# A change to a kernel

A Trainium2 kernel in raw Bass. Each change is traced through the code before it is run; then its result is given, and at the end why.

## The inputs

From the reference program:

~~~python
D_MODEL = 1024
BATCH = 1
SEQ = 2048
DEPTH = 1
CHUNK = 64
N_META = 16
HEAD_DIM = 64
N_Q_HEADS = 16
N_KV_HEADS = 2
Q_PER_KV = N_Q_HEADS // N_KV_HEADS
ATTN_WIDTH = N_Q_HEADS * HEAD_DIM
KV_WIDTH = N_KV_HEADS * HEAD_DIM
WINDOW = 128
WINDOW_CHUNKS = WINDOW // CHUNK
ROT_DIM = HEAD_DIM // 4
ROPE_THETA = 500000.0
POOL_WINDOWS = (2, 4, 8, 16)
N_POOL_GROUPS = len(POOL_WINDOWS)
POOL_WIDTH = D_MODEL
POOL_GROUP_DIM = POOL_WIDTH // N_POOL_GROUPS
MIX_WIDTH = ATTN_WIDTH + POOL_WIDTH
SPLIT_SIZES = (ATTN_WIDTH, KV_WIDTH, KV_WIDTH, ATTN_WIDTH, POOL_WIDTH, POOL_WIDTH)
IN_WIDTH = sum(SPLIT_SIZES)
SPLIT_POINTS = tuple(int(s) for s in np.cumsum(SPLIT_SIZES)[:-1])
EPS = 1e-6
NEG_INF = -1e30
kernel_name = "hymba_swa_sink_pool_hybrid"
_drawn_inputs = setup_inputs
def setup_inputs(seed: int = 0) -> dict:
    key = jax.random.key(seed)
    ks = jax.random.split(key, 9)
    f32 = jnp.float32
    x = jax.random.normal(ks[0], (BATCH, SEQ, D_MODEL), f32)
    meta_tokens = jax.random.normal(ks[1], (N_META, D_MODEL), f32)
    norm_gain = 1.0 + 0.02 * jax.random.normal(ks[2], (DEPTH, D_MODEL), f32)
    w_in = jax.random.normal(ks[3], (DEPTH, D_MODEL, IN_WIDTH), f32) * (D_MODEL ** -0.5)
    attn_sinks = jax.random.normal(ks[4], (DEPTH, N_Q_HEADS), f32)
    w_pool = jax.random.normal(ks[5], (DEPTH, N_POOL_GROUPS, POOL_GROUP_DIM, POOL_GROUP_DIM), f32) * (POOL_GROUP_DIM ** -0.5)
    pool_scale = 1.0 + 0.1 * jax.random.normal(ks[6], (DEPTH, POOL_WIDTH), f32)
    w_out = jax.random.normal(ks[7], (DEPTH, MIX_WIDTH, D_MODEL), f32) * (MIX_WIDTH ** -0.5)
    final_norm_gain = 1.0 + 0.02 * jax.random.normal(ks[8], (D_MODEL,), f32)
    return {"x": x, "meta_tokens": meta_tokens, "norm_gain": norm_gain, "w_in": w_in,
            "attn_sinks": attn_sinks, "w_pool": w_pool, "pool_scale": pool_scale,
            "w_out": w_out, "final_norm_gain": final_norm_gain}
def setup_inputs(seed=0):
    import zlib
    import numpy as np
    out = dict(_drawn_inputs(seed))
    spreads = {}
    factors = {'meta_tokens': 2.77, 'norm_gain': 5.472, 'attn_sinks': 8.0, 'final_norm_gain': 2.996}
    for name, (base, spread) in spreads.items():
        noise = np.random.default_rng([zlib.crc32(name.encode()), seed]).standard_normal(out[name].shape)
        drawn = base * np.exp(spread * noise) if base else spread * noise
        out[name] = jnp.asarray(drawn.astype(out[name].dtype))
    for name, factor in factors.items():
        out[name] = (out[name] * factor).astype(out[name].dtype)
    return out
~~~

## The kernel

This version passes the check below. Parts that the changes do not touch are left out, as marked.

~~~python
from contextlib import ExitStack
import numpy as np
import concourse.bass as bass
from concourse import mybir
F32 = mybir.dt.float32
F32R = mybir.dt.float32r
ACT = mybir.ActivationFunctionType
ALU = mybir.AluOpType
AXX = mybir.AxisListType.X
P = 128
D = 1024
KT = D // P
SEQ = 2048
META = 16
CH = 64
HD = 64
HALVES = 2
TOK = SEQ // HALVES
NTT = TOK // P
NCH = TOK // CH
TB = 512
NTB = TOK // TB
HT = 8
PT = 8
NG = 4
KEYS = META + 2 * CH
KPITCH = KEYS + META
# ... lines 28 to 34 stand in the diff
GROUP_BLOCKS = 4
B_BLOCKS = NG * GROUP_BLOCKS
PRODUCTS = 7
C_STEPS = PRODUCTS * KT
C_BLOCKS = C_STEPS // 2
C_MID = PRODUCTS * (KT - 1)
TG = 2
TPG = NTT // TG
C_ADDS = PRODUCTS * TPG
PAIR0 = 3
NPROD = PRODUCTS * (HT - PAIR0)
# ... lines 46 to 55 left out
def build(nc, x, meta, wa, wu, wb, wp, wq, gain_n, gain_f, consts, ident_d, rot, rot_meta, out):
# ... lines 57 to 62 left out
    with ctx:
# ... lines 64 to 73 left out
        zh, zh_at = place("zh", [P, NTT, KT, P], F32R)
        zl, zl_at = place("zl", [P, NTT, KT, P], F32R)
        rows_in = [at(offset + 4 * TPG * D, name, [P, TPG, NTB, TB]) for name, offset in (("rows0", zh_at), ("rows1", zl_at))]
# ... lines 77 to 80 left out
        cuh = at(cu_at, "cuh", [P, 4, D], F32R)
        cul = at(cu_at + 16 * D, "cul", [P, 4, D], F32R)
        curaw = at(cu_at + 32 * D, "curaw", [P, 4, D])
# ... lines 84 to 87 left out
        rows = [[rows_in[0][:, t, :, :] for t in range(TPG)], [gates[:, NTB * t:NTB * (t + 1), 0:TB] for t in range(TPG)]]
        gainf1 = gates[:, HT - NTB:HT, TB:2 * TB]
# ... lines 90 to 100 left out
        junk = at(pool_at + 12288, "junk", [P, D])
# ... lines 102 to 109 left out
        xr = at(r_at, "xr", [P, 4, D])
        s4h, s4l = (at(r_at + 8 * D * i, name, [P, 4, 4, P], F32R) for i, name in enumerate(("s4h", "s4l")))
        s1f, s4f = (at(r_at + 8 * D * i, name, [P, 4, 4, P]) for i, name in enumerate(("s1f", "s4f")))
# ... lines 113 to 119 left out
        vtok, vtok_at = place("vtok", [P, NTT, P])
        gainf = at(vtok_at, "gainf", [P, D])
# ... lines 122 to 131 left out
        stat, _ = place("stat", [P, 72])
# ... lines 133 to 139 left out
        sinks, pscale = cst[:, 10:18], cst[:, 18:26]
        wh, wl = wsplit[:, :, 0, :], wsplit[:, :, 1, :]
        mx, negm, sarg, esink = (stat[:, 8 * i:8 * i + 8] for i in range(4))
        den, dsum, rden, pgate = (stat[:, 8 * i:8 * i + 8] for i in range(4, 8))
        f_ss, f_sd, f_rs = (stat[:, 8 * i:8 * i + 4] for i in range(3))
# ... lines 145 to 150 stand in the diff
        PTB, PTM = (SPARE, OB), PB[0]
        def sem(name):
            return ctx.enter_context(nc.semaphore(name))
        x_last, x_part = sem("x_last"), sem("x_part")
        ident_in = sem("ident_in")
# ... lines 156 to 158 left out
        gf_in = sem("gf_in")
# ... lines 160 to 164 left out
        out_last = sem("out_last")
# ... lines 166 to 182 left out
        vw_in = sem("vw_in")
        u_in, u_sum, u_pool, u_halo = (sem("u_" + n) for n in ("in", "sum", "pool", "halo"))
        gs_hi, gs_lo, gs_first = sem("gs_hi"), sem("gs_lo"), sem("gs_first")
        c_done, h_add, r_copy = sem("c_done"), sem("h_add"), sem("r_copy")
        t_in, t_step, wt_out = sem("t_in"), sem("t_step"), sem("wt_out")
# ... lines 188 to 199 stand in the diff
        ta_step, ta_in, ta_out = sem("ta_step"), {i: sem(f"ta_in{i}") for i in range(HT - 3, HT + 1)}, {i: sem(f"ta_out{i}") for i in range(HT - 3, HT + 1)}
        ws_in = [sem(f"ws_in{i}") for i in range(2)]
        za_out, za_back = sem("za_out"), sem("za_back")
        g_out, g_back = sem("g_out"), sem("g_back")
        q_sum, q_hi, q_lo = sem("q_sum"), sem("q_hi"), sem("q_lo")
# ... lines 205 to 213 left out
        def quarter(z, tokens, rows):
            return z[:, 4 * tokens:4 * tokens + 4, 4 * rows:4 * rows + 4, :]
# ... lines 216 to 239 left out
        def queries(j, half):
            return qk[:, half * NCH // 2:(half + 1) * NCH // 2, 1 + j, :]
# ... lines 242 to 249 left out
        ANEW = [True, True, False, True, False, False, False]
        def c_bank(p, t):
            return ps[:, BANK[p] + t, :]
        def step_done(eng, h, s):
# ... lines 254 to 256 left out
            else:
                eng.wait_ge(c_done, C_ADDS * h + TPG * (p + 1))
# ... lines 259 to 274 left out
        def slot_free(eng, h, pos, after_a=False):
            if isinstance(pos, int) and pos == 2:
                eng.wait_ge(pb_done[0], USES * h + 2)
            elif not isinstance(pos, int) or pos > 2:
                eng.wait_ge(pb_done[1], USES * h + pos - 1 - (SKIP if after_a else 0))
            elif h > 0:
# ... lines 281 to 288 left out
        def _(sp):
            def load(b, slot, src, size=1024, slot_first=False):
                if not slot_first:
                    sp.wait_ge(w_lo, b - 1)
                sp.dma_start(wraw[:, slot, 0:size], src).then_inc(w_in[slot], 16)
            def load_pool(g):
# ... lines 295 to 300 stand in the diff
                        sp.wait_ge(cu_lo, i - 3)
                    sp.dma_start(curaw[:, i % 4, :], wu[g, ct]).then_inc(cu_in[i % 4], 16)
            load_pool(0)
            load_pool(1)
            for t in range(2):
                sp.dma_start(xr[:, t, :], x[0, t]).then_inc(x_first[t], 16)
            sp.dma_start(gainn[:, :], gain_n).then_inc(gn_first, 16)
            load_pool(2)
            load_pool(3)
            for t in range(2, 4):
                sp.dma_start(xr[:, t, :], x[0, t]).then_inc(x_first[t], 16)
            load(0, 0, wa[0], slot_first=True)
            load(1, 1, wa[1], slot_first=True)
            for h in range(HALVES):
# ... lines 315 to 317 left out
                def gates_out(j):
                    sp.wait_ge(pb_free[0], FREES * h + j + 1 + CREDIT)
                    sp.wait_ge(pb_free[1], FREES * h + j + 1 + CREDIT)
                    sp.dma_start(gd[j], gstage[:, :]).then_inc(g_out, 16)
# ... lines 322 to 325 left out
                def gates_back(c):
                    cols = slice(4 * CH * c, 4 * CH * (c + 1))
                    sp.dma_start(gates[:, 0:HT - 1, cols], gd[:, :, cols].rearrange("j p t -> p j t")).then_inc(g_back, 16)
                for i in range(1, 1 + PAIR0):
# ... lines 330 to 333 left out
                    if i == 1:
                        sp.wait_ge(z_hi, NTT * (h + 1))
                        sp.wait_ge(z_lo, NTT * (h + 1))
                        for part, z in enumerate((zh, zl)):
                            sp.dma_start(za[part].rearrange("p t (k c) -> p t k c", c=P), quarter(z, 1, 0).bitcast(F32)).then_inc(za_out, 16)
                for b in range(NBLK):
                    sp.wait_ge(w_lo, block_s(h, b) - 1)
                    for half, (jj, prod) in enumerate(STREAM[2 * b:2 * b + 2]):
                        if prod > 3:
                            sums_out(sp, jj)
                        sp.dma_start(wraw[:, b % 2, half * TB:half * TB + TB], weight_of(PAIR0 + jj, prod)).then_inc(ws_in[b % 2], 16)
                    gates_behind(b)
                if h == 0:
                    composed(sp)
# ... lines 348 to 350 left out
                sp.wait_ge(g_out, 16 * (HT - 1) * (h + 1))
                sp.wait_ge(x_done, NPROD * h + place_of(HT - 1, 6) + 1)
                gates_back(0)
                sp.wait_ge(x_done, NPROD * h + place_of(HT - 1, 5) + 1)
                for part, z in enumerate((zh, zl)):
                    sp.dma_start(quarter(z, 1, 0).bitcast(F32), za[part].rearrange("p t (k c) -> p t k c", c=P)).then_inc(za_back, 16)
# ... lines 357 to 361 left out
                with sp.Fori(1, NG) as g:
                    for r in range(2):
                        load(block_b(h, g, r), r, wc[g, r])
                    for r in range(2):
                        load(block_b(h, g, 2 + r), r, wb[g, r])
                for p, (_, w_src) in enumerate(FACTORS):
                    if h == 0 and p == 2:
                        sp.wait_ge(wt_out, 16 * 2 * KT)
# ... lines 370 to 383 stand in the diff
            gp = nc.gpsimd
            gp.memset(warm[:, :].bitcast(F32), 0.0).then_inc(zero_r, 1)
            gp.dma_start(ident[:, :], ident_d).then_inc(ident_in, 16)
            gp.dma_start(cst[:, :], consts).then_inc(const_in, 16)
            gp.dma_start(rotm[:, :, :], rot_meta).then_inc(const_in, 16)
            gp.dma_start(meta_rows[:, :], meta).then_inc(meta_in, 16)
            gp.memset(kw[:, :], 0.0).then_inc(s_done, CREDIT)
            gp.memset(vw[:, 0, :], 0.0).then_inc(o_gate, CREDIT)
            gp.memset(vw[:, 1, :], 0.0).then_inc(o_done, CREDIT)
            def load_tables(h):
                gp.dma_start(cos_t[:, :], rot[h, 0]).then_inc(rot_tab, 16)
                gp.dma_start(sin_t[:, :], rot[h, 1]).then_inc(rot_tab, 16)
            def store_row(h, tg, t):
                pool.wait_ge(f_out, NTT * h + TPG * tg + t + 1)
                gp.dma_start(out[h, TPG * (1 - tg) + t].rearrange("p (b n) -> p b n", n=TB), rows[tg][t]).then_inc(out_done[tg], 16)
            def store_product(g):
                pool.wait_ge(cm_sb, 2 * g + 2)
                for dt in range(2):
                    gp.dma_start(wc[g, dt], cout[:, g % 2, dt, :]).then_inc(wc_out[g % 2], 16)
            def load_rows(h, t):
                pool.wait_ge(z_t, NTT * h + t - 4 + 1)
                gp.dma_start(xr[:, t - 4, :], x[h, t]).then_inc(x_in[t - 4], 16)
            FIRST, EARLY = 4, 2
            def weights_in(i):
# ... lines 408 to 410 left out
                for tile in range(2):
                    gp.dma_start(qk[:, NCH // 2 * tile:NCH // 2 * (tile + 1), slot, :],
                                 chunks(wa[2 + 2 * (PAIR0 + i // 2) + tile])[:, i % 2:NCH:2, :]).then_inc(ta_in[slot], 16)
            def weights_sum(i):
# ... lines 415 to 417 left out
                for k, (o, a, b) in enumerate(((b11, b12, b11), (b12, b22, b12), (b22, b22, b11), (b21, b21, b22))):
                    gp.tensor_tensor(o, a, b, ALU.subtract).then_inc(ta_step, 1)
                    pool.wait_ge(ta_step, 4 * i + k + 1)
                gp.dma_start(chunks(wat[i // 2].rearrange("p q n -> p (q n)"))[:, i % 2:2 * NCH:2, :], qk[:, :, slot, :]).then_inc(ta_out[slot], 16)
# ... lines 422 to 424 left out
            for h in range(HALVES):
# ... lines 426 to 450 left out
                if h == 0:
# ... lines 452 to 462 left out
                    for kv in range(2):
                        last = gp.tensor_tensor(vmm[:, META * kv:META * kv + META], vm[:, :], cst[:, kv:kv + 1].to_broadcast([P, META]), ALU.mult)
# ... lines 465 to 477 left out
                def quarters_in(i):
                    if i > 0:
                        pool.wait_ge(wt_out, 16 * i)
                    cols = slice(i % 4 * TB // 2, (i % 4 + 1) * TB // 2)
                    gp.dma_start(tq[:, :, :], wq[:, i // 4, :, cols].rearrange("q p n -> p q n")).then_inc(t_in, 16)
                def quarters_sum(i):
                    b11, b12, b21, b22 = (tq[:, q, :] for q in range(4))
                    pool.wait_ge(t_in, 16 * (i + 1))
                    for k, (o, a, b) in enumerate(((b11, b12, b11), (b12, b22, b12), (b22, b22, b11), (b21, b21, b22))):
                        gp.tensor_tensor(o, a, b, ALU.subtract).then_inc(t_step, 1)
                        pool.wait_ge(t_step, 4 * i + k + 1)
                    cols = slice(i % 4 * TB // 2, (i % 4 + 1) * TB // 2)
                    gp.dma_start(wt[:, i // 4, :, cols].rearrange("q p n -> p q n"), tq[:, :, :]).then_inc(wt_out, 16)
                pool.wait_ge(rot_done, (1 + HT) * (h + 1))
                gp.memset(ubuf[:, 0:PRE - META], 0.0).then_inc(u_halo, 1)
# ... lines 493 to 508 left out
                gp.tensor_tensor(gsl_first[:, :], gates[:, 0, 0:TB], gsh[:, 0, :].bitcast(F32), ALU.subtract).then_inc(gs_first, 1)
# ... lines 510 to 512 left out
                gp.dma_start(gainf[:, :], gain_f).then_inc(gf_in, 16)
                if h + 1 < HALVES:
                    gp.dma_start(gainn[:, :], gain_n).then_inc(gn_in, 16)
                    pool.wait_ge(p_gate, PT * (h + 1))
                    load_tables(h + 1)
                for tg in (1, 0):
                    for t in range(TPG):
                        gp.dma_start(rows_in[tg][:, t, :, :], x[h, TPG * (1 - tg) + t].rearrange("p (b n) -> p b n", n=TB)).then_inc(res_in[tg], 16)
                if h + 1 < HALVES:
                    pool.wait_ge(c_used, C_MID * h + 1)
                    pool.wait_ge(wt_out, 16 * 2 * KT)
                    for t in range(TPG):
# ... lines 525 to 530 stand in the diff
                pool.wait_ge(out_done[tg], 16 * TPG * (HALVES - tg))
        @block.scalar
        def _(act):
            sc = nc.scalar
            def split_hi(h, pos, slot, size=1024, after_a=False):
                if isinstance(pos, tuple):
# ... lines 537 to 542 left out
                sc.activation(wh[:, slot, 0:size], wraw[:, slot, 0:size], ACT.Copy).then_inc(w_hi, 1)
            def square(src, junk, acc):
                return sc.activation(junk, src, ACT.Square, scale=1.0 / 32.0, accum_out=acc)
            def z_head(h, t):
# ... lines 547 to 550 left out
                square(xr[:, t % 4, :], junk[:, :], ssq[:, t % 4:t % 4 + 1]).then_inc(z_ssq, 1)
                act.wait_ge(z_ssq, NTT * h + t + 1)
                sc.activation(std[:, t % 4:t % 4 + 1], ssq[:, t % 4:t % 4 + 1], ACT.Sqrt, bias=epst).then_inc(z_std, 1)
            def z_tail(h, t):
                act.wait_ge(z_t, NTT * h + t + 1)
                sc.activation(zh[:, t, :, :].rearrange("p k t -> p (k t)"),
                              ps[:, z_bank(h, t):z_bank(h, t) + 2, :].rearrange("p b n -> p (b n)"), ACT.Copy).then_inc(z_hi, 1)
            def final_stats(h, t, spill=junk[:, :].rearrange("p (b n) -> p b n", n=TB)):
                k = NTT * h + t
                tg, i = divmod(t, TPG)
                act.wait_ge(h_add, C_ADDS * h + TPG * (5 + tg) + i + 1)
                src, bias = rows[tg][i], epst
                if tg > 0:
                    act.wait_ge(f_bias, h + 1)
                    src, spill, bias = src[:, 1, :], spill[:, 1, :], f_b1[:, i:i + 1]
                square(src, spill, f_ss[:, t % 4:t % 4 + 1]).then_inc(f_ssq, 1)
                act.wait_ge(f_ssq, k + 1)
                sc.activation(f_sd[:, t % 4:t % 4 + 1], f_ss[:, t % 4:t % 4 + 1], ACT.Sqrt, bias=bias).then_inc(f_std, 1)
            def copy_meta(count):
# ... lines 570 to 575 stand in the diff
                        act.wait_ge(cm_done, 2 * (g - 1))
                    act.wait_ge(cu_in[i % 4], 16 * (i // 4 + 1))
                    sc.activation(cuh[:, i % 4, :], curaw[:, i % 4, :], ACT.Copy).then_inc(cu_hi, 1)
            def copy_product(g, parts=range(2)):
                if g >= 2:
                    act.wait_ge(wc_out[g % 2], 16 * 2 * (g // 2))
                for part in parts:
                    act.wait_ge(cm_done, 2 * g + part + 1)
                    sc.activation(cout[:, g % 2, :, part * TB:part * TB + TB].rearrange("p d (k c) -> p k d c", c=P),
                                  ps[:, 2 * part:2 * part + 2, :].rearrange("p b (j d c) -> p (b j) d c", d=2, c=P),
                                  ACT.Copy).then_inc(cm_sb, 1)
            for h in range(HALVES):
                if h == 0:
                    act.wait_ge(eps_r, 1)
                    sc.activation(f_sd[:, 3:4], epst, ACT.Sqrt)
# ... lines 591 to 613 left out
                def to_rotary(h, a, r):
                    for tb in range(NTB):
# ... lines 616 to 618 left out
                        i = sc.activation(rotsrc[:, tb * TB:tb * TB + TB], ps[:, PB[tb], :], ACT.Copy)
# ... lines 620 to 694 left out
                for q, (jj, prod) in enumerate(STREAM):
                    j = PAIR0 + jj
                    if prod in (7, 1, 6):
# ... lines 698 to 700 left out
                        there = z_keep(j) if prod == 7 else queries(j, 0 if prod == 1 else 1)
# ... lines 702 to 704 left out
                    if prod in (5, 3):
# ... lines 706 to 715 left out
                        src = gate_tile_at(h, j)[:, tb * TB:tb * TB + TB] if prod == 5 or j + 1 == HT else s_bank(j, prod)
# ... lines 717 to 722 left out
                def exponents(n):
                    act.wait_ge(s_negm, n + 1)
                    for kv in range(2):
                        for u in range(4):
                            i = sc.activation(probs[:, u, kv * KEYS:kv * KEYS + KEYS], score_tile(u, kv), ACT.Exp,
                                              bias=negm[:, 4 * kv + u:4 * kv + u + 1], scale=SCALE,
                                              accum_out=den[:, 4 * kv + u:4 * kv + u + 1])
# ... lines 730 to 736 left out
                def attend_group(g, last):
                    for sub in range(4):
# ... lines 739 to 762 left out
                        for kv in range(2):
                            sc.activation(pt[:, kv, :], ps[:, PTB[kv], :], ACT.Copy).then_inc(pt_hi, 1)
                        for u in range(4):
                            i = sc.activation(ptm[0:32, u * P:u * P + P], ps[32 * u:32 * u + 32, PTM, 0:P], ACT.Copy)
                        i.then_inc(pt_hi, 1)
                        act.wait_ge(pt_hi, 4 * n + 3)
                        sc.activation(ptm[64:96, :], ptm[0:32, :].bitcast(F32), ACT.Copy).then_inc(pt_hi, 1)
                        copy_out(1)
                        if not (last and sub == 3):
# ... lines 772 to 776 left out
                def gated_hi(s):
# ... lines 778 to 782 left out
                    sc.activation(gsh[:, s % 4, :], FACTORS[p][0][:, k, :], ACT.Copy).then_inc(gs_hi, 1)
# ... lines 784 to 788 left out
                for s in range(C_STEPS):
# ... lines 790 to 792 left out
                    elif s % 2 == 0 and h + 1 < HALVES:
# ... lines 794 to 797 left out
                    if p == 4 and k % 2 == 1:
                        t = k // 2
                        act.wait_ge(h_add, C_ADDS * h + TPG + t + 1)
                        act.wait_ge(sum4, KT * h + NTB * t + 1)
                        act.wait_ge(gs_lo, (C_STEPS - 1) * h + 2 * KT + NTB * t)
                        sc.activation(rows[1][t][:, 0, :], rows_in[1][:, t, 0, :], ACT.Copy).then_inc(r_copy, 1)
                        square(rows_in[1][:, t, 0, :], junk[:, 0:TB], f_s1[:, t:t + 1]).then_inc(f_early, 1)
                        act.wait_ge(f_early, TPG * h + t + 1)
                    if p == 5 and k < 4 and h + 1 < HALVES:
# ... lines 807 to 814 stand in the diff
            def split_lo(b, slot, size=1024):
                dve.wait_ge(w_hi, b + 1)
                ve.tensor_tensor(wl[:, slot, 0:size], wraw[:, slot, 0:size], wh[:, slot, 0:size].bitcast(F32), ALU.subtract).then_inc(w_lo, 1)
            def hold():
                ve.memset(small[:, 13:14], 0.0)
# ... lines 820 to 822 left out
            def z_head(h, t):
                i = t % 4
                dve.wait_ge(z_std, NTT * h + t + 1)
                ve.reciprocal(rstd[:, i:i + 1], std[:, i:i + 1]).then_inc(z_rstd, 1)
                dve.wait_ge(z_rstd, NTT * h + t + 1)
                ve.scalar_tensor_tensor(xr[:, i, :], xr[:, i, :], rstd[:, i:i + 1], gainn[:, :], ALU.mult, ALU.mult).then_inc(z_norm, 1)
            def z_tail(h, t):
                dve.wait_ge(z_hi, NTT * h + t + 1)
                ve.tensor_tensor(zl[:, t, :, :].rearrange("p k t -> p (k t)"),
                                 ps[:, z_bank(h, t):z_bank(h, t) + 2, :].rearrange("p b n -> p (b n)"),
                                 zh[:, t, :, :].rearrange("p k t -> p (k t)").bitcast(F32), ALU.subtract).then_inc(z_lo, 1)
            def final_rows(h, t, parts=(slice(0, NTB),)):
                k = NTT * h + t
                i = t % 4
                dve.wait_ge(f_std, k + 1)
                ve.reciprocal(f_rs[:, i:i + 1], f_sd[:, i:i + 1]).then_inc(f_rstd, 1)
                dve.wait_ge(f_rstd, k + 1)
                row = rows[t // TPG][t % TPG]
                gain = (gainf[:, :].rearrange("p (b n) -> p b n", n=TB), gainf1)[t // TPG]
                if t == TPG:
                    dve.wait_ge(gf_in, 32 * (h + 1))
                for part in parts:
                    ve.scalar_tensor_tensor(row[:, part, :], row[:, part, :], f_rs[:, i:i + 1], gain[:, part, :], ALU.mult, ALU.mult).then_inc(f_out, 1)
            def map_split(g):
                if g >= 2:
                    dve.wait_ge(cm_done, 2 * (g - 1))
                dve.wait_ge(cp_in[g % 2], 16 * (g // 2 + 1))
                ve.tensor_copy(cph[:, g % 2, :], cpraw[:, g % 2, :]).then_inc(cp_hi, 1)
# ... lines 851 to 856 stand in the diff
                    ve.tensor_tensor(cul[:, i % 4, :], curaw[:, i % 4, :], cuh[:, i % 4, :].bitcast(F32), ALU.subtract).then_inc(cu_lo, 1)
            map_split(0)
            turned_lo(0)
            map_split(1)
            turned_lo(1)
# ... lines 862 to 875 left out
            for h in range(HALVES):
# ... lines 877 to 880 left out
                def swap(r):
# ... lines 882 to 885 left out
                    ve.tensor_tensor(swapped[:, :], swapped[:, :], sin_t[:, :], ALU.mult).then_inc(rot_sin, 1)
                def times_cos(r):
                    dve.wait_ge(rot_sw, r + 1)
                    ve.tensor_tensor(rotsrc[:, :], rotsrc[:, :], cos_t[:, :], ALU.mult).then_inc(rot_cos, 1)
                def rotate(r, dst):
# ... lines 891 to 893 left out
                    ve.tensor_tensor(dst, rotsrc[:, :].rearrange("p (c t) -> p c t", t=CH),
                                     swapped[:, :].rearrange("p (c t) -> p c t", t=CH), ALU.add).then_inc(rot_done, 1)
                def meta_sum(dst, count):
                    dve.wait_ge(m_done, count + 1)
                    ve.tensor_reduce(dst, ps[:, SPARE, 2 * P:2 * P + 2 * META].rearrange("p (l t) -> p t l", l=2), AXX, ALU.add).then_inc(m_ev, 1)
                def silu(dst, use, count, tb):
                    dve.wait_ge(tanh_r, count)
                    ve.scalar_tensor_tensor(dst, wsum[:, tb * TB:tb * TB + TB], 1.0, ps[:, PB[tb], :], ALU.add, ALU.mult).then_inc(pb_free[tb], 1)
# ... lines 902 to 988 left out
                for q, (jj, prod) in enumerate(STREAM):
                    j = PAIR0 + jj
                    r = (1 + HT) * h + 1 + j
                    if prod in (2, 4):
                        half = prod // 4
# ... lines 994 to 1111 left out
                def add_rows(p, t):
                    dve.wait_ge(c_done, C_ADDS * h + TPG * p + t + 1)
                    for tg, dh in GOES[p]:
                        there = rows_in[tg][:, t, dh, :]
                        ve.tensor_tensor(rows[1][t][:, 1, :] if p == 6 else there, c_bank(p, t), there, ALU.add).then_inc(h_add, 1)
                gated_lo(2)
                for s in range(C_STEPS):
                    b = s // 2 + 1
                    if s % 2 == 0 and (b < C_BLOCKS or h + 1 < HALVES):
# ... lines 1121 to 1124 left out
                    if p == 0:
# ... lines 1126 to 1129 left out
                        ve.tensor_tensor(asum[:, k, :], gate_half[2][:, k, :], gate_half[3][:, k, :], ALU.add).then_inc(sum1, 1)
                        dve.wait_ge(sum1, KT * h + k + 1)
                        ve.tensor_tensor(gate_half[2][:, k, :], gate_half[0][:, k, :], gate_half[2][:, k, :], ALU.subtract).then_inc(sum3, 1)
                    if p == 1 and k == 0:
                        dve.wait_ge(gs_first, h + 1)
                    if p == 1:
                        dve.wait_ge(sum3, KT * h + k + 1)
                        ve.tensor_tensor(gate_half[0][:, k, :], asum[:, k, :], gate_half[0][:, k, :], ALU.subtract).then_inc(sum2, 1)
                    if p == 3:
                        if k == 0:
                            dve.wait_ge(sum2, KT * (h + 1))
                        ve.tensor_tensor(gate_half[1][:, k, :], gate_half[1][:, k, :], gate_half[0][:, k, :], ALU.subtract).then_inc(sum4, 1)
# ... lines 1142 to 1146 left out
                    if p == 5 and k < 4 and h + 1 < HALVES:
# ... lines 1148 to 1150 left out
                    if p == 6 and k == 2:
                        dve.wait_ge(f_early, TPG * (h + 1))
                        dve.wait_ge(r_copy, TPG * (h + 1))
                        ve.tensor_tensor(f_b1, f_s1, epst.to_broadcast([P, TPG]), ALU.add).then_inc(f_bias, 1)
                    if p == 6 and 2 <= k < 2 + TPG:
# ... lines 1156 to 1166 stand in the diff
            def rhs_z(z, tb, k):
                return z[:, tb * (TB // P):(tb + 1) * (TB // P), k, :]
            def project_k0():
                pe.wait_ge(w_hi, block_a(h, 0) + 1)
                for pair in range(2):
                    cols = slice(2 * P * pair, 2 * P * (pair + 1))
                    pe.wait_ge(z_hi, NTT * h + 2 * pair + 2)
                    for k in range(KT):
                        te.matmul(ps[:, 0, cols], wh[:, 0, k * P:k * P + P], zh[:, 2 * pair:2 * pair + 2, k, :], start=pair == 0 and k == 0, stop=False)
                pe.wait_ge(w_lo, block_a(h, 0) + 1)
                for k in range(KT):
                    te.matmul(ps[:, 0, :], wl[:, 0, k * P:k * P + P], rhs_z(zh, 0, k), start=False, stop=False)
                pe.wait_ge(z_lo, NTT * h + 4)
                for k in range(KT):
                    last = te.matmul(ps[:, 0, :], wh[:, 0, k * P:k * P + P], rhs_z(zl, 0, k), start=False, stop=k == KT - 1)
                last.then_inc(pb_done[0], 1)
            def project(slot, tb, k0, k1, bank=None):
                bank = tb if bank is None else bank
                for k in range(k0, k1):
                    w_h, w_l = wh[:, slot, k * P:k * P + P], wl[:, slot, k * P:k * P + P]
                    te.matmul(ps[:, PB[bank], :], w_h, rhs_z(zh, tb, k), start=k == 0, stop=False)
                    te.matmul(ps[:, PB[bank], :], w_h, rhs_z(zl, tb, k), start=False, stop=False)
                    last = te.matmul(ps[:, PB[bank], :], w_l, rhs_z(zh, tb, k), start=False, stop=k == KT - 1)
                if k1 == KT:
                    last.then_inc(pb_done[bank], 1)
                return last
            def project_meta(slot):
                for k in range(KT):
                    last = te.matmul(ps[0:2 * META, SPARE, 0:2 * P], zm[:, k, :, :].rearrange("p l t -> p (l t)"),
                                     wsplit[:, slot, :, k * P:k * P + P], start=k == 0, stop=k == KT - 1)
                last.then_inc(m_prod, 1)
            def turn_meta(count):
                pe.wait_ge(m_sb, count + 1)
                for l in range(2):
                    last = te.matmul(ps[:, SPARE, 2 * P:2 * P + 2 * META], mprod[0:2 * META, l * P:l * P + P],
                                     ident[0:2 * META, 0:2 * META], start=l == 0, stop=l == 1)
                last.then_inc(m_done, 1)
            def z_transpose(h, t):
                pe.wait_ge(z_norm, NTT * h + t + 1)
                if h == 0 and t in (2, 3):
                    pe.wait_ge(z_lo, t - 1)
                elif t == 6:
                    pe.wait_ge(rot_in, 2 * (1 + HT) * h + 1)
                elif t > 3:
                    pe.wait_ge(z_lo, NTT * h + t - 2)
                    if h == 0:
                        pe.wait_ge(cm_sb, 2 * NG)
                    elif t < 6:
                        pe.wait_ge(z_lo, NTT * h + t - 1)
                elif t == 3:
                    pe.wait_ge(z_lo, NTT * h + 1)
                elif h > 0:
                    pe.wait_ge(h_add, C_ADDS * h - (TPG if t < 2 else 0))
                for k in range(KT):
                    last = te.transpose(ps[:, z_bank(h, t) + k // 4, (k % 4) * P:(k % 4) * P + P], xr[:, t % 4, k * P:k * P + P], ident[:, :])
                last.then_inc(z_t, 1)
            pe.wait_ge(zero_r, 1)
            with pe.Fori(0, WARM // 4):
                for _ in range(4):
                    te.matmul(ps[:, SPARE, 0:KPITCH], warm[:, 0:P], warm[:, :], start=True, stop=True)
            pe.wait_ge(ident_in, 16)
            def product(g):
                pe.wait_ge(cp_lo, g + 1)
                for part in range(2):
                    if g > 0:
# ... lines 1232 to 1238 stand in the diff
                            u_h, u_l = (w[:, i % 4, k * P:k * P + P] for w in (cuh, cul))
                            po = ps[:, k // 2, k % 2 * 2 * P:(k % 2 + 1) * 2 * P]
                            te.matmul(po, u_h, m_h, start=ct == 0 and k % 2 == 0, stop=False)
                            te.matmul(po, u_h, m_l, start=False, stop=False)
                            last = te.matmul(po, u_l, m_h, start=False, stop=ct == 1 and k % 2 == 1)
                    last.then_inc(cm_done, 1)
            for h in range(HALVES):
# ... lines 1246 to 1255 left out
                else:
                    for t in range(4):
                        z_transpose(h, t)
                    pe.wait_ge(h_add, C_ADDS * h)
# ... lines 1260 to 1264 left out
                pe.wait_ge(z_lo, NTT * h + 1)
# ... lines 1266 to 1272 left out
                pe.wait_ge(z_lo, NTT * (h + 1))
                project(0, 1, 0, 4, bank=0)
                if h == 0:
                    pe.wait_ge(zm_step, 4)
                    for k in range(KT):
                        last = te.transpose(ps[:, SPARE, k * META:k * META + META], meta_rows[:, k * P:k * P + P], ident[0:META, 0:META])
                    last.then_inc(zm_step, 1)
# ... lines 1280 to 1298 left out
                for m in range(NTT):
                    last = te.transpose(ps[:, m // 4, (m % 4) * P:(m % 4) * P + P], wsum[:, m * P:m * P + P], ident[:, :])
# ... lines 1301 to 1319 left out
                for q, (jj, prod) in enumerate(STREAM):
# ... lines 1321 to 1338 left out
                    for k in range(4):
                        at_w = (q % 2 * 4 + k) * P
                        w_h, w_l = wh[:, q // 2 % 2, at_w:at_w + P], wl[:, q // 2 % 2, at_w:at_w + P]
                        te.matmul(bank, w_h, z_h[:, :, k, :], start=anew and k == 0, stop=False, skip_group_check=True)
                        te.matmul(bank, w_h, z_l[:, :, k, :], start=False, stop=False, skip_group_check=True)
                        last = te.matmul(bank, w_l, z_h[:, :, k, :], start=False, stop=k == 3, skip_group_check=True)
# ... lines 1345 to 1348 left out
                def scores(n, c):
                    pe.wait_ge(ks_in, n + 1)
                    for u in range(4):
                        for kv in range(2):
                            rows_kv = slice(kv * HD, kv * HD + HD)
                            window = slice(META * (1 - kv), META * (1 - kv) + KEYS)
                            last = te.matmul(score_tile(u, kv), qk[rows_kv, c, 1 + 2 * u:3 + 2 * u, :].rearrange("p j t -> p (j t)"),
# ... lines 1356 to 1359 left out
                def attend_group(g, last_group):
                    for sub in range(4):
# ... lines 1362 to 1391 left out
                        def transposes(kv):
                            for u in range(4):
                                last = te.transpose(ps[:, PTB[kv], u * P:u * P + P], probs[:, u, kv * KPITCH:kv * KPITCH + 2 * CH], ident[:, :])
                            return last
# ... lines 1396 to 1402 left out
                        te.transpose(ps[:, PTM, 0:P], pmeta[:, :, :, :].rearrange("p u k t -> p (u k t)"), ident[:, :])
# ... lines 1404 to 1413 left out
                        for kv in range(2):
                            te.matmul(ps[kv * HD:kv * HD + HD, OB, :], vw[:, kv, :], pt[:, kv, :], start=True, stop=False)
                        if very_last:
                            project(slot, 1, KT - 1, KT)
                        pe.wait_ge(pt_lo, n + 1)
# ... lines 1419 to 1427 stand in the diff
                    else:
                        pe.wait_ge(gs_lo, (C_STEPS - 1) * h + s)
                    for t in ts:
                        if k == 0 and p == 1 and t == 0:
                            pe.wait_ge(o_gate, NCH * (h + 1) + CREDIT)
                        elif k == 0 and p == 1 and t == PB[0] - BANK[1]:
                            for tb in range(NTB):
                                pe.wait_ge(pb_free[tb], FREES * (h + 1) + CREDIT)
                        elif k == 0 and p > 1:
                            pe.wait_ge(h_add, C_ADDS * h + TPG * (p - 2) + t + 1)
# ... lines 1438 to 1446 stand in the diff
                        last.then_inc(c_used, 1)
# ... lines 1448 to 1457 stand in the diff
    inv = (np.float32(500000.0) ** (-np.arange(half, dtype=np.float32) * np.float32(2.0 / (HD // 4)))).astype(np.float32)
    ang = np.arange(META + SEQ, dtype=np.float32)[None, :] * inv[:, None]
    cos, sin = np.cos(ang).astype(np.float32), np.sin(ang).astype(np.float32)
    c = np.ones((HD, META + SEQ), np.float32)
    s = np.zeros((HD, META + SEQ), np.float32)
    c[0:half], c[half:2 * half] = cos, cos
    s[0:half], s[half:2 * half] = -sin, sin
    return np.concatenate([c, c]), np.concatenate([s, s])
def kernel(x, meta_tokens, norm_gain, w_in, attn_sinks, w_pool, pool_scale, w_out, final_norm_gain):
# ... lines 1467 to 1473 left out
    def tiles(cols):
        t = w[:, np.stack(cols)]
        return np.ascontiguousarray(t.reshape(KT, P, len(cols), P).transpose(2, 1, 0, 3).reshape(len(cols), P, KT * P))
    cols = [np.arange(k0, k0 + P), np.arange(v0, v0 + P)]
    for j in range(HT):
        cols += [q0 + pairs[j], g0 + pairs[j]]
    wa = tiles(cols)
    cols = []
    for g in range(NG):
        cols += [np.arange(p0 + (2 * g + i) * P, p0 + (2 * g + i + 1) * P) for i in range(2)]
    wb = tiles(cols).reshape(NG, 2, P, KT * P)
    wu = np.ascontiguousarray(w[:, u0:p0].T.reshape(NG, 2, P, D))
    wp = np.ascontiguousarray(np.asarray(w_pool)[0].reshape(NG, 2, P, 2 * P).transpose(0, 2, 1, 3).reshape(NG, P, 4 * P))
    rows = np.concatenate(pairs + [HT * P + np.arange(PT * P)])
    wq = np.asarray(w_out)[0][rows].reshape(2, KT // 2, 2, P, 2, TB).transpose(0, 4, 1, 3, 2, 5).reshape(4, KT // 2, P, 2 * TB)
# ... lines 1489 to 1520 left out
~~~

## The check

Each version is built for the chip and then run in the instruction-level simulator with its race detector on. The run must end, and the outputs must be finite and agree with the reference within bounds. A version can fail by a data race, a semaphore race, a deadlock, NaN or inf, wrong values, a read of memory that it has not written, or a refusal by the build. The simulator fills memory that was never written with NaN and refuses most reads of bytes that still belong to an earlier tile. The race detector takes semaphore waits and drains, with what follows from them, as order. Queue order serves between TensorE's matmuls and transposes, except in the row-tile case below; on another engine it does not order a compute instruction's write after an earlier compute instruction's read, whatever the distance. It also counts as data races, when nothing orders them, two engines on one PSUM bank and 32-partition quadrant, reads included; two matmuls from different row tiles of one tiling mode into one bank and quadrant; and two Pool instructions in which different Q7 cores both read or both write the same 16 partitions, the cores being counted from each operand's start partition. A wait on an engine's compute instruction covers its earlier compute instructions. Most reads of SBUF or PSUM bytes last written under another tensor's name are refused, padding included.

## Change 1, to the kernel above

~~~diff
--- before.py
+++ after.py
@@ -28,7 +28,7 @@
 META0 = 2 * CH
 EPS = 1e-6
 SOFTMAX_STEPS = 5
-WARM = 28
+WARM = 20
 SCALE = HD ** -0.5
 PRE = 32
 A_TILES = 2 + 2 * HT
@@ -145,6 +145,7 @@
         ssq, std, rstd = small[:, 0:4], small[:, 4:8], small[:, 8:12]
         epst = small[:, 12:13]
         f_s1, f_b1 = stat[:, 4:8], stat[:, 12:16]
+        f_p1 = stat[:, 24:25]
         nsinks = stat[:, 64:72]
         ps = ctx.enter_context(nc.psum_tensor("ps", [P, 8, TB], F32))
         OB, SPARE, PB = 4, 5, (6, 7)
@@ -188,12 +189,15 @@
         sum1, sum2, sum3, sum4 = (sem(f"sum{i}") for i in range(1, 5))
         f_ssq, f_std, f_rstd, f_out = sem("f_ssq"), sem("f_std"), sem("f_rstd"), sem("f_out")
         f_early, f_bias = sem("f_early"), sem("f_bias")
+        f_part, f_gain, f_last = sem("f_part"), sem("f_gain"), sem("f_last")
         zero_r = sem("zero_r")
         eps_r = sem("eps_r")
         psc_r = sem("psc_r")
         cu_in = [sem(f"cu_in{i}") for i in range(4)]
         cp_in = [sem(f"cp_in{i}") for i in range(2)]
         cu_hi, cu_lo, cp_hi, cp_lo = sem("cu_hi"), sem("cu_lo"), sem("cp_hi"), sem("cp_lo")
+        cu_first = [sem(f"cu_first{i}") for i in range(2)]
+        cu_first_hi, cu_first_lo = sem("cu_first_hi"), sem("cu_first_lo")
         cm_done, cm_sb = sem("cm_done"), sem("cm_sb")
         wc_out = [sem(f"wc_out{i}") for i in range(2)]
         p_gate = sem("p_gate")
@@ -295,6 +299,12 @@
                 if g >= 2:
                     sp.wait_ge(cp_lo, g - 1)
                 sp.dma_start(cpraw[:, g % 2, :], wp[g]).then_inc(cp_in[g % 2], 16)
+                if g == 0:
+                    for ct in range(2):
+                        sp.dma_start(curaw[:, ct, 0:D // 2], wu[0, ct][:, 0:D // 2]).then_inc(cu_first[ct], 16)
+                    for ct in range(2):
+                        sp.dma_start(curaw[:, ct, D // 2:D], wu[0, ct][:, D // 2:D]).then_inc(cu_in[ct], 16)
+                    return
                 for ct in range(2):
                     i = 2 * g + ct
                     if i >= 4:
@@ -370,14 +380,16 @@
                     for i in range(KT // 2):
                         load(block_c(h, KT // 2 * p + i), i % 2, w_src[i])
             for t in range(TPG):
-                sp.wait_ge(f_out, NTT * (HALVES - 1) + TPG + t + 1)
+                if t + 1 < TPG:
+                    sp.wait_ge(f_out, NTT * (HALVES - 1) + TPG + t + 1)
                 there = out[HALVES - 1, t].rearrange("p (b n) -> p b n", n=TB)
                 if t + 1 < TPG:
                     sp.dma_start(there, rows[1][t]).then_inc(out_last, 16)
                 else:
+                    sp.wait_ge(f_out, NTT * HALVES)
+                    sp.dma_start(there[:, 1, :], rows[1][t][:, 1, :]).then_inc(out_last, 16)
+                    sp.wait_ge(f_last, 1)
                     sp.dma_start(there[:, 0, :], rows[1][t][:, 0, :]).then_inc(out_last, 16)
-                    sp.wait_ge(f_out, NTT * HALVES + 1)
-                    sp.dma_start(there[:, 1, :], rows[1][t][:, 1, :]).then_inc(out_last, 16)
             sp.wait_ge(out_last, 16 * (TPG + 1))
         @block.gpsimd
         def _(pool):
@@ -525,6 +537,10 @@
                         gp.dma_start(xr[:, t, :], x[h + 1, t]).then_inc(x_in[t], 16)
                 pool.wait_ge(gs_lo, (C_STEPS - 1) * h + 4 * KT - 1)
                 gp.dma_start(gainf1, gain_f.rearrange("p (b n) -> p b n", n=TB)).then_inc(gf_in, 16)
+                if h + 1 == HALVES:
+                    pool.wait_ge(f_bias, HALVES)
+                    pool.wait_ge(gf_in, 32 * HALVES)
+                    gp.tensor_tensor(rows[1][TPG - 1][:, 0, :], rows[1][TPG - 1][:, 0, :], gainf1[:, 0, :], ALU.mult).then_inc(f_gain, 1)
                 for t in range(TPG):
                     store_row(h, 0, t)
             for tg in range(TG):
@@ -570,6 +586,14 @@
                 act.wait_ge(m_prod, count + 1)
                 sc.activation(mprod[0:2 * META, :], ps[0:2 * META, SPARE, 0:2 * P], ACT.Copy).then_inc(m_sb, 1)
             def turned_hi(g):
+                if g == 0:
+                    for ct in range(2):
+                        act.wait_ge(cu_first[ct], 16)
+                        sc.activation(cuh[:, ct, 0:D // 2], curaw[:, ct, 0:D // 2], ACT.Copy).then_inc(cu_first_hi, 1)
+                    for ct in range(2):
+                        act.wait_ge(cu_in[ct], 16)
+                        sc.activation(cuh[:, ct, D // 2:D], curaw[:, ct, D // 2:D], ACT.Copy).then_inc(cu_hi, 1)
+                    return
                 for ct in range(2):
                     i = 2 * g + ct
                     if i >= 4:
@@ -807,8 +831,21 @@
                         z_head(h + 1, k)
                     if p == 6 and 1 <= k < 1 + TPG:
                         final_stats(h, k - 1)
-            for t in range(TPG, NTT):
+            for t in range(TPG, NTT - 1):
                 final_stats(HALVES - 1, t)
+            src, spill = rows[1][TPG - 1][:, 1, :], junk[:, TB:2 * TB]
+            act.wait_ge(h_add, C_ADDS * HALVES)
+            sc.activation(spill[:, 0:TB // 2], src[:, 0:TB // 2], ACT.Square, scale=1.0 / 32.0, accum_out=f_p1).then_inc(f_ssq, 1)
+            act.wait_ge(f_ssq, NTT * HALVES)
+            sc.activation(f_p1, f_p1, ACT.Identity, bias=f_b1[:, 3:4]).then_inc(f_part, 1)
+            act.wait_ge(h_add, C_ADDS * HALVES + 1)
+            sc.activation(spill[:, TB // 2:TB], src[:, TB // 2:TB], ACT.Square, scale=1.0 / 32.0, accum_out=f_ss[:, 3:4]).then_inc(f_ssq, 1)
+            act.wait_ge(f_part, 1)
+            act.wait_ge(f_ssq, NTT * HALVES + 1)
+            sc.activation(f_sd[:, 3:4], f_ss[:, 3:4], ACT.Sqrt, bias=f_p1).then_inc(f_std, 1)
+            act.wait_ge(f_gain, 1)
+            act.wait_ge(f_rstd, NTT * HALVES)
+            sc.activation(rows[1][TPG - 1][:, 0, :], rows[1][TPG - 1][:, 0, :], ACT.Copy, scale=f_rs[:, 3:4]).then_inc(f_last, 1)
         @block.vector
         def _(dve):
             ve = nc.vector
@@ -851,6 +888,14 @@
                 dve.wait_ge(cp_hi, g + 1)
                 ve.tensor_tensor(cpl[:, g % 2, :], cpraw[:, g % 2, :], cph[:, g % 2, :].bitcast(F32), ALU.subtract).then_inc(cp_lo, 1)
             def turned_lo(g):
+                if g == 0:
+                    for ct in range(2):
+                        dve.wait_ge(cu_first_hi, ct + 1)
+                        ve.tensor_tensor(cul[:, ct, 0:D // 2], curaw[:, ct, 0:D // 2], cuh[:, ct, 0:D // 2].bitcast(F32), ALU.subtract).then_inc(cu_first_lo, 1)
+                    for ct in range(2):
+                        dve.wait_ge(cu_hi, ct + 1)
+                        ve.tensor_tensor(cul[:, ct, D // 2:D], curaw[:, ct, D // 2:D], cuh[:, ct, D // 2:D].bitcast(F32), ALU.subtract).then_inc(cu_lo, 1)
+                    return
                 for ct in range(2):
                     i = 2 * g + ct
                     dve.wait_ge(cu_hi, i + 1)
@@ -1156,11 +1201,20 @@
                         if k == 2:
                             dve.wait_ge(gf_in, 32 * h + 16)
                         final_rows(h, k - 2)
-                for t in range(TPG):
+                for t in range(TPG if h + 1 < HALVES else TPG - 1):
                     add_rows(PRODUCTS - 1, t)
                     if h + 1 == HALVES and t > 0:
                         final_rows(h, TPG + t - 1)
-            final_rows(HALVES - 1, NTT - 1, parts=(0, 1))
+            t = TPG - 1
+            for part in range(2):
+                cols = slice(part * TB // 2, (part + 1) * TB // 2)
+                dve.wait_ge(c_done, C_ADDS * (HALVES - 1) + TPG * (PRODUCTS - 1) + t + part + 1)
+                ve.tensor_tensor(rows[1][t][:, 1, cols], c_bank(PRODUCTS - 1, t)[:, cols], rows_in[1][:, t, 1, cols], ALU.add).then_inc(h_add, 1)
+            final_rows(HALVES - 1, NTT - 2)
+            dve.wait_ge(f_std, NTT * HALVES)
+            ve.reciprocal(f_rs[:, 3:4], f_sd[:, 3:4]).then_inc(f_rstd, 1)
+            dve.wait_ge(f_rstd, NTT * HALVES)
+            ve.scalar_tensor_tensor(rows[1][t][:, 1, :], rows[1][t][:, 1, :], f_rs[:, 3:4], gainf1[:, 1, :], ALU.mult, ALU.mult).then_inc(f_out, 1)
         @block.tensor
         def _(pe):
             te = nc.tensor
@@ -1232,7 +1286,9 @@
                         pe.wait_ge(cm_sb, 2 * (g - 1) + part + 1)
                     for ct in range(2):
                         i = 2 * g + ct
-                        if part == 0:
+                        if g == 0 and part == 0:
+                            pe.wait_ge(cu_first_lo, ct + 1)
+                        elif g == 0 or part == 0:
                             pe.wait_ge(cu_lo, i + 1)
                         m_h, m_l = (w[:, g % 2, ct * 2 * P:(ct + 1) * 2 * P] for w in (cph, cpl))
                         for k in range(4 * part, 4 * part + 4):
@@ -1419,9 +1475,9 @@
                         te.matmul(ob, vmeta[0:96, :], ptm[0:96, :], start=False, stop=True).then_inc(o_done, 1)
                 for g in range(NG):
                     attend_group(g, g == NG - 1)
-                def step(s, ts=range(TPG)):
+                def step(s, ts=range(TPG), c0=0, c1=TB):
                     p, k = divmod(s, KT)
-                    slot, half = s // 2 % 2, slice(s % 2 * TB, s % 2 * TB + TB)
+                    slot, half = s // 2 % 2, slice(s % 2 * TB + c0, s % 2 * TB + c1)
                     pe.wait_ge(w_lo, block_c(h, s // 2) + 1)
                     if s == 0:
                         pe.wait_ge(gs_first, h + 1)
@@ -1438,9 +1494,9 @@
                         low = gsl_first if s == 0 else gsl[:, s % 4, :]
                         g_h, g_l = gsh[:, s % 4, t * P:t * P + P], low[:, t * P:t * P + P]
                         w_h, w_l = wh[:, slot, half], wl[:, slot, half]
-                        te.matmul(c_bank(p, t), g_h, w_h, start=ANEW[p] and k == 0, stop=False, skip_group_check=True)
-                        te.matmul(c_bank(p, t), g_h, w_l, start=False, stop=False, skip_group_check=True)
-                        last = te.matmul(c_bank(p, t), g_l, w_h, start=False, stop=k == KT - 1, skip_group_check=True)
+                        te.matmul(c_bank(p, t)[:, c0:c1], g_h, w_h, start=ANEW[p] and k == 0, stop=False, skip_group_check=True)
+                        te.matmul(c_bank(p, t)[:, c0:c1], g_h, w_l, start=False, stop=False, skip_group_check=True)
+                        last = te.matmul(c_bank(p, t)[:, c0:c1], g_l, w_h, start=False, stop=k == KT - 1, skip_group_check=True)
                         if k == KT - 1:
                             last.then_inc(c_done, 1)
                     if k < KT - 1:
@@ -1448,10 +1504,14 @@
                 for s in range(C_STEPS - 4):
                     step(s)
                 S = C_STEPS
-                last_steps = [((S - 4, S - 3), (0, 1)), ((S - 2, S - 1), (0,)), ((S - 2, S - 1), (1,)), (range(S - 4, S), (2,)), (range(S - 4, S), (3,))]
+                last_steps = [((S - 4, S - 3), (0, 1)), ((S - 2, S - 1), (0,)), ((S - 2, S - 1), (1,)), (range(S - 4, S), (2,))]
                 for steps, ts in [(range(S - 4, S), range(TPG))] if h + 1 < HALVES else last_steps:
                     for s in steps:
                         step(s, ts)
+                if h + 1 == HALVES:
+                    for c0 in (0, TB // 2):
+                        for s in range(S - 4, S):
+                            step(s, (TPG - 1,), c0, c0 + TB // 2)
 _INS = ["x", "meta", "wa", "wu", "wb", "wp", "wq", "gain_n", "gain_f", "consts", "ident", "rot", "rot_meta"]
 def rotary_tables():
     half = HD // 4 // 2
~~~

### Trace

1. Hunks in order.
- `WARM` goes from 28 to 20: the warm-up `Fori` on PE.
- `f_p1 = stat[:, 24:25]`: one new column name.
- New semaphores: `f_part`, `f_gain`, `f_last`, `cu_first[0..1]`, `cu_first_hi`, `cu_first_lo`.
- `load_pool(0)`: `curaw` slots 0 and 1 arrive as column halves.
- SP's last store: `rows[1][3]` half 1 first, then half 0 after `f_last`.
- Pool: a multiply of `rows[1][3][:, 0, :]` by `gainf1[:, 0, :]`, counted by `f_gain`.
- ACT and DVE: `turned_hi(0)` and `turned_lo(0)` in halves.
- ACT tail: the last row's square in two column halves, through `f_p1`, and a scaled copy.
- DVE tail: the last add in two column halves, then the last row's scaling.
- PE `product(0)`: waits `cu_first_lo` in part 0 and `cu_lo` in part 1.
- PE `step`: columns `c0:c1`; for the last half, token tile 3 runs twice, 256 columns each.

2. Constants: `NTT` = 8, `TPG` = 4, `KT` = 8, `C_STEPS` = 56, `C_ADDS` = 28, `HALVES` = 2. `WARM // 4` is 5, so the warm loop makes 20 matmuls. Nothing waits on a count from that loop, so this hunk is closed.

3. Does `f_p1` land on live bytes? Column 24 is `esink[:, 0:1]`, an attention statistic. `f_ss` has 0:4, `f_s1` 4:8, `f_sd` 8:12, `f_b1` 12:16, `f_rs` 16:20, so no final statistic shares column 24. The first write follows `act.wait_ge(h_add, C_ADDS * HALVES)`; that wait covers DVE's attention work, far earlier on the queue. The bytes are under the one tensor `stat`. Column 24 is safe.

4. Split of the first `wu` blocks. SP sends `curaw[:, 0, 0:512]` on `cu_first[0]` and `curaw[:, 1, 0:512]` on `cu_first[1]`, then columns 512:1024 on `cu_in[0]` and `cu_in[1]`. Each semaphore has one DMA in flight at this stage, and ACT waits for the full 16. Block 4 later waits for 16·(4//4+1) = 32 on `cu_in[0]`, which still has one DMA per use.
- DVE waits `cu_first_hi` 1, 2, then `cu_hi` 1, 2. `cu_lo` therefore ends group 0 at 2, as before.
- PE part 0 uses k = 0..3, columns 0:512, after `cu_first_lo` 1 and 2. Part 1 uses k = 4..7, columns 512:1024, after `cu_lo` 1 and 2.
- Reload of slot 0 waits `cu_lo` ≥ 1, which comes after both half reads of slot 0 on DVE, and each of those follows the ACT copy of that half. This group closes.

5. Does the tail count right?
- PE: `c_done` is incremented at k = 7 for each tile. Up to product 6, tile 2 of the last half this is 28 + 24 + 3 = 55. The two column passes give 56 and 57. DVE waits 28 + 24 + 3 + part + 1 = 56, then 57.
- `h_add`: 55 after tile 2, then 56 and 57. ACT waits 56 before the first square and 57 before the second.
- `f_ssq`: 15 after t = 6, then 16 and 17; ACT waits 16 and 17.
- `f_std`: `final_rows(1, 6)` waits 15 and the last row waits 16. ACT's t = 6 needs `h_add` 55, already given.
- `f_out`: 16 at the end; SP waits `NTT * HALVES` = 16. `out_last` is 16·5, from three whole rows and two halves.
No cycle shows.

6. Pool's multiply: operands are `gates[:, 6, 0:512]` and `gates[:, 6, 512:1024]`, both SBUF, which Pool may use. It waits `f_bias` 2, which DVE gives after `r_copy` 8, so ACT's copies into `rows[1][t][:, 0, :]` are covered. `gf_in` 64 covers `gainf1`. ACT's in-place scaling waits `f_gain` and `f_rstd` 16, and SP's store waits `f_last`. DVE touches only half 1 of that row. This chain is ordered.

7. PSUM in the two-pass tail. Does DVE's first half-add run beside PE's second pass, and on which banks?
- `c_bank(p, t)` is `ps[:, BANK[p] + t, :]`, and `ps` is `[P, 8, TB]` with 512 fp32 in the last dimension, that is 2 KiB: one bank per tile. For p = 6, t = 3 both column passes target one bank, all 128 partitions.
- PE pass 1: s = 52..55, `[:, 0:256]`; the matmul of s = 55 carries `c_done` to 56.
- DVE: `dve.wait_ge(c_done, ... t + part + 1)` = 56, then `ve.tensor_tensor(..., c_bank(PRODUCTS - 1, t)[:, cols], ...)` reads columns 0:256 of that bank.
- PE pass 2: s = 52..55 again, writing `[:, 256:512]` of that same bank.

8. Is there a wait that holds pass 2 until the half-add is done? In `step`, `pe.wait_ge(w_lo, block_c(h, s // 2) + 1)` repeats thresholds pass 1 already met, and `pe.wait_ge(gs_lo, (C_STEPS - 1) * h + s)` likewise. The `h_add` wait stands under `elif k == 0 and p > 1`, and here k = 4..7, so it is not reached. Nothing PE waits on in pass 2 follows the half-add, and nothing DVE waits on for part 0 follows pass 2: 56 is reached before pass 2 ends, by PE's own first increment.

9. Does the disjoint column range save it? The Trainium skill's PSUM page says that accesses by two different engines collide by bank and 32-partition quadrant, disjoint columns of that bank included, and asks for semaphores by bank rather than by address. The check counts such pairs as a race. Before the change the last tile was added only after its whole bank was done, and the neighbour tile being written lay in another bank. Here reader and writer share bank and all four quadrants. Pass 2 has 4 steps of 3 matmuls at 256 columns, issued right behind the increment, so overlap is the ordinary timing as well as an unordered pair.

10. Accumulation in pass 2: `ANEW[6]` is False, so no matmul in it has `start` True and no written-bits are cleared; columns 256:512 keep their earlier partial sum. Values would be right, so the fault is the conflict alone.

11. Weighing: the front-end split, the Pool multiply, `f_p1` and the counts close. The fault left is certain on every schedule, since no semaphore separates DVE's read of columns 0:256 from PE's writes of 256:512 in bank `BANK[6] + 3`. No deadlock or build refusal is seen ahead of it. The forecast is that the race detector reports a PSUM bank conflict between the first half-add and the second column pass.

Verdict before the run: it fails with a data race (chance of passing: 4 in 100).

### Result

The version failed with a data race.

~~~text
PsumBankConflict: PSUM bank conflict (core 0): DVE READ(ps) and the earlier PE WRITE(ps) both use PSUM bank 3, partitions 0-31, and nothing orders them: the earlier instruction is PE instruction #5621 and engine DVE is only synchronized with PE instructions through #5609.
Prior Instruction I-11819 :  PE Matmult out=[dt.float32@ps_set+1792:[[4096, 128], [1, 256]]] in=[dt.float32r@wsplit_70_set+2816:[[4096, 128], [1, 256]], dt.float32r@gsl_54_set+1920:[[2048, 128], [1, 128]]] start_tensor_calc=False stop_tensor_calc=True tile_size=(128, 128) tile_position=(0, 0)  update:S[c_done]++1
Current Instruction I-5288 : DVE TensorTensor wait:S[c_done]>=56 out=[dt.float32@gates_all_62_set+7168:[[16384, 128], [1, 256]]] in=[dt.float32@ps_set+1536:[[4096, 128], [1, 256]], dt.float32@rows1_52_set+3584:[[4096, 128], [1, 256]]] op=AluOpType.add  update:S[h_add]++1
~~~

## Trying a fix

Steps 7 to 9 found this. DVE's read at `ps_set+1536` runs after `c_done` 56, while PE instruction #5621 writes at `+1792` in bank 3; DVE covers PE only through #5609. The `t + part + 1` threshold must cover pass 2 before either half-add.

~~~diff
--- before.py
+++ after.py
@@ -1207,7 +1207,7 @@
                         final_rows(h, TPG + t - 1)
             t = TPG - 1
+            dve.wait_ge(c_done, C_ADDS * HALVES + 1)
             for part in range(2):
                 cols = slice(part * TB // 2, (part + 1) * TB // 2)
-                dve.wait_ge(c_done, C_ADDS * (HALVES - 1) + TPG * (PRODUCTS - 1) + t + part + 1)
                 ve.tensor_tensor(rows[1][t][:, 1, cols], c_bank(PRODUCTS - 1, t)[:, cols], rows_in[1][:, t, 1, cols], ALU.add).then_inc(h_add, 1)
             final_rows(HALVES - 1, NTT - 2)
~~~

The last column pass raises `c_done` to 57, so both half-adds follow every write to bank 3. PE's second pass needs no `h_add` from them, so no cycle arises. The halves still feed ACT's two squares at `h_add` 56 and 57, and the other counts stand. The remaining risk is a fault in the tail that the first report hid, in `f_p1`, Pool's multiply or ACT's scaled copy; their printed chains close. Chance of passing: 90 in 100.

The patched version passed the check.

The run confirms that waiting for `c_done` 57 clears the reported conflict; the patched version was not run on a chip. This cures the fault, because both half-adds now read the last bank after its last write. It gives up the overlap of the first half-add with pass 2. The two PE passes and ACT's two squares remain. The passing run covers the split loads and the Pool multiply only together with the rest.

## Why change 1 failed

Two engines that use one PSUM bank and quadrant with nothing to order them conflict, disjoint columns included. The rule comes from the check's text and from the PSUM page of the Trainium skill. Before the change the last add read its bank only once all columns were complete. The conflict is real on a chip too: the page measured PSUM_COLLISION and mostly wrong data for colliding reads.

The trace in hindsight. Steps 7 to 9 decided it and hold. Step 10 says "Values would be right". That follows for the written-bits, with no `start` at k = 4..7, but not on a chip, where the skill page says that colliding readers mostly get wrong data. Step 5's `h_add` 55 rests on `GOES`, which is left out, and step 3's claim about column 24 rests on left-out attention code. The message settles `BANK[6]` as 0, left open in step 7. The patched version keeps the split loads, the Pool multiply and `f_p1`, so those doubts close in the simulator.

To carry over. When a matmul output is split by columns so that its first part can be evacuated early, check whether the remaining columns lie in the same PSUM bank and quadrants; if so, order the read and the next pass, by holding back one or the other, or send the pass to another bank.
